# A change to a kernel

A Trainium2 kernel in raw Bass. Each change is traced through the code before it is run; then its result is given, and at the end why.

## The inputs

From the reference program:

~~~python
D_MODEL = 1024
BATCH = 1
SEQ = 128
DEPTH = 2
DEC_BATCH = 1
DEC_SEQ = 512
PAST_LEN = 128
GRID_W = 64
N_EVEN = (DEPTH + 1) // 2
N_ODD = DEPTH // 2
RET_WIDTH = 3 * D_MODEL // 4
RET_DV = 128
RET_HEADS = RET_WIDTH // RET_DV
RET_DK = 128
RET_CHUNK = 128
ROPE_BASE = 10000.0
FNET_WIDTH = D_MODEL // 4
FNET_GROUPS = 4
FNET_GDIM = FNET_WIDTH // FNET_GROUPS
AB_IN = 2 * RET_HEADS * RET_DK + 2 * RET_WIDTH + FNET_WIDTH
AB_MIX = RET_WIDTH + FNET_WIDTH
CONV_K = 31
PEER_HEADS = 8
PEER_NKEYS = 128
PEER_EXPERTS = PEER_NKEYS * PEER_NKEYS
PEER_TOPK = 16
PEER_DQ = 256
PEER_DQH = PEER_DQ // 2
PEER_BLOCK = 128
EPS = 1e-6
GN_EPS = 1e-5
kernel_name = "hybrid_retention_fnet_conformer_peer_diffusion_step"
F32 = jnp.float32
_drawn_inputs = setup_inputs
def setup_inputs(seed: int = 0) -> dict:
    key = jax.random.key(seed)
    ks = jax.random.split(key, 32)
    def nrm(k, shape, scale):
        return jax.random.normal(k, shape, F32) * scale
    D = D_MODEL
    decay_base = jnp.asarray(np.log(2.0 ** (5.0 + np.arange(RET_HEADS)) - 1.0), F32)
    return {
        "x_prompt": nrm(ks[0], (BATCH, SEQ, D), 1.0),
        "x_sample": nrm(ks[1], (DEC_BATCH, DEC_SEQ, D), 1.0),
        "state_ret_fwd": nrm(ks[2], (DEC_BATCH, N_EVEN, RET_HEADS, RET_DK, RET_DV), 1.0),
        "state_ret_bwd": nrm(ks[3], (DEC_BATCH, N_EVEN, RET_HEADS, RET_DK, RET_DV), 1.0),
        "c": nrm(ks[4], (DEC_BATCH, D), 1.0),
        "c_ctx": nrm(ks[5], (D,), 1.0),
        "norm_gain": 1.0 + nrm(ks[6], (DEPTH, 2, D), 0.02),
        "final_gain": 1.0 + nrm(ks[7], (D,), 0.02),
        "ada_w": nrm(ks[8], (DEPTH, D, 6 * D), 0.5 * D ** -0.5),
        "ada_b": nrm(ks[9], (DEPTH, 6 * D), 0.02),
        "ab_w_in": nrm(ks[10], (N_EVEN, D, AB_IN), D ** -0.5),
        "ab_w_out": nrm(ks[11], (N_EVEN, AB_MIX, D), AB_MIX ** -0.5),
        "ret_decay_fwd": decay_base[None, :] + nrm(ks[12], (N_EVEN, RET_HEADS), 0.05),
        "ret_decay_bwd": decay_base[None, :] + nrm(ks[13], (N_EVEN, RET_HEADS), 0.05),
        "conv_w_in": nrm(ks[14], (N_ODD, D, 2 * D), D ** -0.5),
        "conv_dw_w": nrm(ks[15], (N_ODD, CONV_K, D), CONV_K ** -0.5),
        "conv_dw_b": nrm(ks[16], (N_ODD, D), 0.02),
        "conv_ln_g": 1.0 + nrm(ks[17], (N_ODD, D), 0.02),
        "conv_ln_b": nrm(ks[18], (N_ODD, D), 0.02),
        "conv_w_out": nrm(ks[19], (N_ODD, D, D), D ** -0.5),
        "peer_w_q": nrm(ks[20], (DEPTH, D, PEER_HEADS * PEER_DQ), D ** -0.5),
        "peer_sub_keys": nrm(ks[21], (DEPTH, PEER_HEADS, 2, PEER_NKEYS, PEER_DQH), PEER_DQH ** -0.5),
        "peer_u": nrm(ks[22], (DEPTH, PEER_EXPERTS, D), D ** -0.5),
        "peer_v": nrm(ks[23], (DEPTH, PEER_EXPERTS, D), PEER_HEADS ** -0.5),
    }
def setup_inputs(seed=0):
    import zlib
    import numpy as np
    out = dict(_drawn_inputs(seed))
    spreads = {}
    factors = {'final_gain': 2.87, 'conv_dw_b': 6.812, 'conv_ln_g': 8.0, 'conv_ln_b': 8.0}
    for name, (base, spread) in spreads.items():
        noise = np.random.default_rng([zlib.crc32(name.encode()), seed]).standard_normal(out[name].shape)
        drawn = base * np.exp(spread * noise) if base else spread * noise
        out[name] = __import__('jax').numpy.asarray(drawn.astype(out[name].dtype))
    for name, factor in factors.items():
        out[name] = (out[name] * factor).astype(out[name].dtype)
    return out
~~~

## The kernel

This version passes the check below. Parts that the changes do not touch are left out, as marked.

~~~python
from contextlib import ExitStack
import numpy as np
import concourse.bass as bass
from concourse import mybir
F32 = mybir.dt.float32
U32 = mybir.dt.uint32
ALU = mybir.AluOpType
ACT = mybir.ActivationFunctionType
AX = mybir.AxisListType
P = 128
D = 1024
KT = D // P
BLOCKS = 5
LATENT = BLOCKS - 1
T = BLOCKS * P
HEADS = 6
DK = 128
GRID_W = 64
RW = HEADS * DK
HALF = RW // 2
TAPS = 31
PAD = TAPS // 2
UW = (P + 2 * PAD) + (LATENT * P + 2 * PAD)
YW = UW - 2 * PAD
LAT_Y = P + 2 * PAD
PHEADS = 8
TOPK = 16
NKEYS = 128
EXPERTS = NKEYS * NKEYS
AHEAD = 2
U_RING, V_RING = 4, 8
QC = 2 * P
ADA2 = 6 * D // QC
PE_TILES = 2
NQ = BLOCKS * PHEADS
LATE = PHEADS - AHEAD
EPS = 1e-6
GN_EPS = 1e-5
LOWEST = -3.0e38
LAYERS = 2
C_IDENT, C_IOTA, C_POS = 0, 128, 144
C_REL, C_MASK = 148, 404
C_ROPE = 660
C_DFTF = C_ROPE + 2 * LATENT * 64
C_DFTP = C_DFTF + 256
C_KEEP = C_REL
C_ALL = C_DFTP + 256
def constants():
    c = np.zeros((P, C_ALL), np.float32)
# ... lines 50 to 52 left out
    c[:, C_POS:C_POS + 4] = np.stack([p + 1, P - 1 - p, P - p, p], 1)
    rel = p[None, :] - p[:, None]
    c[:, C_REL:C_REL + P] = np.maximum(rel, 0)
    c[:, C_REL + P:C_REL + 2 * P] = np.maximum(-rel, 0)
# ... lines 57 to 60 left out
    tok = np.arange(LATENT * P).reshape(LATENT, P)
    for half, pos in enumerate((tok // GRID_W, tok % GRID_W)):
        ang = pos.astype(np.float32)[:, :, None] * freqs
        for which, fn in enumerate((np.cos, np.sin)):
            for b in range(LATENT):
                at = C_ROPE + which * LATENT * 64 + b * 64 + half * nf
                c[:, at:at + nf] = fn(ang[b])
    g = 64
# ... lines 69 to 79 left out
    m = m.reshape(2, LATENT, P, n).transpose(2, 0, 1, 3)
    return c, np.ascontiguousarray(m.astype(np.float32))
class Count:
    def __init__(self, sem):
        self.sem, self.base, self.n = sem, 0, 0
    def mark(self, ins):
        ins.then_inc(self.sem, 1)
        self.n += 1
        return self.n
    def now(self):
        return self.base + self.n
    def loop(self, base):
        self.base, self.n = base, 0
def apart(eng, passed, sem, value):
    eng.wait_ge(sem, value)
    eng.sem_inc(passed, 1)
def program(nc, x_in, cond_t, norm_gain, final_gain, ada_w, ada_b, ada_fix_in, ab_w_in, ab_w_out, decays, states,
            conv_w_in, conv_cols, conv_w_out, peer_w_q, keys_t, peer_u, peer_v, const, dft,
            y_out, new_states, mod_rows):
    ctx = ExitStack()
    with ctx:
        def sb(name, shape, dt=F32):
            return ctx.enter_context(nc.sbuf_tensor(name, shape, dt))
        def sem(name):
            return ctx.enter_context(nc.semaphore(name))
        def per_stage(name, n):
            return [sem(f"{name}{i}") for i in range(n)]
        x = sb("x", [P, BLOCKS, D])
        work = sb("work", [P, 5120 + (NQ + AHEAD) * 256])
        hT_t = sb("hT", [P, KT * T])
        bc = sb("bc", [P, 6, D])
# ... lines 111 to 119 left out
        bank = ctx.enter_context(nc.psum_tensor("bank", [P, 8, 512], F32))
# ... lines 121 to 158 left out
        XI_F, ZETA_F, XI_B, ZETA_B = range(4)
# ... lines 160 to 176 left out
        keys = bcf[:, 2 * (NQ + AHEAD) * TOPK:2 * (NQ + AHEAD) * TOPK + (PHEADS + AHEAD) * 256]
        wide_w = [ring[:, i * KT * QC:(i + 1) * KT * QC].rearrange("p (k n) -> p k n", k=KT) for i in range(2)]
# ... lines 179 to 213 left out
        h_ready = per_stage("h_ready", 4)
# ... lines 215 to 243 left out
        out_taken = per_stage("out_taken", LAYERS)
        early_sums = sem("early_sums")
        early_taken = sem("early_taken")
        wq_sums = per_stage("wq_sums", LAYERS); q_ready = per_stage("q_ready", LAYERS)
        keys_in = per_stage("keys_in", LAYERS)
        more_keys_in = sem("more_keys_in")
        q_head = per_stage("q_head", LAYERS); scores = per_stage("scores", LAYERS)
        top_ready = per_stage("top_ready", LAYERS); exp_ready = per_stage("exp_ready", LAYERS)
        scores_read = per_stage("scores_read", LAYERS)
        idx_ready = per_stage("idx_ready", LAYERS); idx_staged = per_stage("idx_staged", 2)
        w_in = per_stage("w_in", 2)
        u_in = per_stage("u_in", U_RING); v_in = per_stage("v_in", V_RING)
        u_free = per_stage("u_free", LAYERS); v_free = per_stage("v_free", LAYERS)
# ... lines 257 to 259 left out
        block_out = per_stage("block_out", LAYERS)
        passed_v = sem("passed_v"); passed_a = sem("passed_a"); passed_p = sem("passed_p")
        y_ready = sem("y_ready"); y_stored = sem("y_stored")
        def tall(w, c0, n):
            return w[:, c0:c0 + n].rearrange("(k p) n -> p k n", p=P)
        def slot(s, n):
            return ring[:, s * 4096:s * 4096 + KT * n].rearrange("p (k n) -> p k n", k=KT)
        chunks = []
        def chunk(parts, s, done, after=None):
            chunks.append((parts, s, done, after))
            return len(chunks) - 1
        CH = 512
        ADA = 6 * D // CH
        ada_c = [chunk([(slot(c % 4, CH), tall(ada_w[0], c * CH, CH))], c % 4, (ada_sums, c + 1)) for c in range(ADA)]
        ab_c = [chunk([(slot(c % 2, HALF), tall(ab_w_in, c * HALF, HALF))], c % 2, (proj, 5 * c + 5))
                for c in range(8)]
        f_c = chunk([(slot(0, 256), tall(ab_w_in, 8 * HALF, 256))], 0, (f_proj, 2))
        dft_c = chunk([(ring[:, 4096:8192].rearrange("p (w b n) -> p w b n", w=2, b=LATENT), dft)], 1, (fseq_sums, 1))
        wo0_c = [chunk([(slot(c, CH), tall(ab_w_out, c * CH, CH))], c, (out_sums[0], 2 * BLOCKS - 1 + c)) for c in range(2)]
        cin_c = [chunk([(slot(c, CH)[:, :, 256 * i:256 * i + 256], tall(conv_w_in, i * D + 256 * c, 256))
                        for i in range(2)], c, (glu_sums, 2 * c + 2),
                       (ab_in[2], 64)) for c in range(4)]
        before_cin = cin_c[0]
        wo1_c = [chunk([(slot(2 + c, CH), tall(conv_w_out, c * CH, CH))], 2 + c, (out_sums[1], 2 * BLOCKS - 1 + c)) for c in range(2)]
        landed_at, so_far = [], [0] * 4
        for parts, s, _, _ in chunks:
            so_far[s] += 16 * len(parts)
            landed_at.append((slot_in[s], so_far[s]))
        def arrived(eng, c):
            eng.wait_ge(*landed_at[c])
        items = [(c, b) for c in range(8) for b in range(BLOCKS)]
        takes, na, nv = [], 0, 0
# ... lines 292 to 300 left out
                 ("a", 2), ("u", 6), ("a", 3), ("u", 7), ("a", 4)]
        norms_before = [0, 1, 1 + BLOCKS, 2 + BLOCKS, 2 + 2 * BLOCKS]
        segs = [(0, P, 0, PAD, 0), (P, LATENT * P, LAT_Y, P + 3 * PAD, 1)]
        def heads3(ap):
            return ap.rearrange("p (b h i) -> p b h i", b=2, h=3)
        def banks3(b0):
            return bank[:, b0:b0 + 2, 0:HALF].rearrange("p b (h i) -> p b h i", h=3)
        def wide(ap, n=DK):
            return ap.rearrange("p (b h) -> p b h", b=2).unsqueeze(3).to_broadcast([P, 2, 3, n])
        def peer_loops(eng, l, two_heads):
            ada = "ada" if l == 0 else None
            pairs = PHEADS // 2
            def block_of(b, what, last_what):
                two_heads(b, 0, what, True)
                with eng.Fori(1, pairs - 1) as h2:
                    two_heads(b, h2, what, False)
                two_heads(b, pairs - 1, last_what, False)
            block_of(0, "early", "late")
            block_of(1, "late", ada)
            with eng.Fori(2, BLOCKS - (l == 0)) as b:
                two_heads(b, 0, ada, True)
                with eng.Fori(1, pairs) as h2:
                    two_heads(b, h2, ada, False)
            if l == 0:
                block_of(BLOCKS - 1, ada, None)
        def part(i, n):
            return slice(i * n, (i + 1) * n) if isinstance(i, int) else bass.ds(i * n, n)
        block = ctx.enter_context(nc.Block())
        @block.sync
        def _(sp):
            def peer_weights(l):
                sp.wait_ge(*((out_sums[0], 2 * BLOCKS - 1), (glu_sums, 2))[l])
                def w_q(h, par):
                    src = tall(peer_w_q[l], h * QC, QC) if isinstance(h, int) else \
                        peer_w_q[l][:, bass.ds(h * QC, QC)].rearrange("(k p) n -> p k n", p=P)
                    sp.dma_start(wide_w[par], src).then_inc(w_in[par], 16)
                for h in range(4):
                    if h >= 2:
                        sp.wait_ge(early_sums, l * PHEADS + h - 1)
                    w_q(h, h % 2)
                sp.wait_ge(h_ready[2 * l + 1], BLOCKS)
                sp.dma_start(keys[:, AHEAD * 256:PHEADS * 256], keys_t[l][:, AHEAD * 256:]).then_inc(more_keys_in, 16)
                sp.dma_start(keys[:, PHEADS * 256:], keys_t[l][:, 0:AHEAD * 256]).then_inc(more_keys_in, 16)
                with sp.Fori(2, PHEADS // 2) as h2:
                    for par in range(2):
                        sp.wait_ge(early_sums, h2 * 2 + par + (l * PHEADS - 1))
                        w_q(h2 * 2 + par, par)
                for h in range(2):
                    sp.wait_ge(early_sums, (l + 1) * PHEADS - 1 + h)
                    w_q(h, h)
                with sp.Fori(1, PHEADS // 2) as h2:
                    for par in range(2):
                        h = h2 * 2 + par
                        sp.wait_ge(wq_sums[l], h * 2 - 2)
                        w_q(h, par)
                if l == 1:
                    return
                sp.wait_ge(wq_sums[0], 2 * PHEADS)
                for j in range(2):
                    sp.dma_start(wide_w[j], tall(ada_w[1], j * QC, QC)).then_inc(w_in[j], 16)
                with sp.Fori(1, ADA2 // 2) as j2:
                    for par in range(2):
                        j = j2 * 2 + par
                        sp.wait_ge(ada2_sums, j - 1)
                        sp.dma_start(wide_w[par], ada_w[1][:, bass.ds(j * QC, QC)].rearrange("(k p) n -> p k n", p=P))\
                            .then_inc(w_in[par], 16)
                        sp.wait_ge(ada2_raw, j)
                        sp.dma_start(mod_rows[1][:, bass.ds(j * QC - 2 * QC, QC)], ada_raw[par]).then_inc(ada2_out[par], 16)
                for par in range(2):
                    j = ADA2 - 2 + par
                    sp.wait_ge(ada2_raw, j + 2)
                    sp.dma_start(mod_rows[1][:, j * QC:(j + 1) * QC], ada_raw[par]).then_inc(ada2_out[par], 16)
                for par in range(2):
                    sp.wait_ge(ada2_out[par], 16 * (ADA2 // 2 + 1))
                sp.dma_start(ada_fix[:, 0, :], mod_rows[1].rearrange("c (r n) -> (c r) n", n=P)).then_inc(ada2_in, 16)
                sp.dma_start(ada_fix[:, 1:4, :], ada_fix_in.rearrange("a p n -> p a n")).then_inc(ada2_in, 16)
            last_in_slot = {}
            for c, (parts, s, done, after) in enumerate(chunks):
                if c == before_cin:
                    peer_weights(0)
# ... lines 381 to 384 left out
                last_in_slot[s] = c
                for dst, src in parts:
                    sp.dma_start(dst, src).then_inc(slot_in[s], 16)
            peer_weights(1)
            for b in range(BLOCKS):
# ... lines 390 to 394 left out
        def _(pool):
            def load(dst, src, s):
                nc.gpsimd.dma_start(dst, src).then_inc(s, 16)
            load(cond, cond_t, cond_in)
            load(rows, ada_b[0:1, :].to_broadcast([2, 6 * D]), loaded)
# ... lines 400 to 405 left out
            def norm_rows(s):
                l, sub = s // 2, s % 2
                for kind in range(2):
                    for i, r in enumerate((3 * sub + 1, 3 * sub)):
                        load(bc[:, 2 * kind + i, :], mod_rows[l, kind:kind + 1, r * D:(r + 1) * D].to_broadcast([P, D]), ab_in[s])
            def gate_rows(s):
                l, sub = s // 2, s % 2
                for kind in range(2):
                    r = 3 * sub + 2
                    load(bc[:, 4 + kind, :], mod_rows[l, kind:kind + 1, r * D:(r + 1) * D].to_broadcast([P, D]), gate_in[s])
            for i, at in enumerate((slice(0, 2 * D), slice(2 * D, 6 * D))):
                pool.wait_ge(rows_ready, i + 1)
                nc.gpsimd.dma_start(mod_rows[0][:, at], rows[:, at]).then_inc(rows_out, 16)
                pool.wait_ge(rows_out, 16 * (i + 1))
                (norm_rows, gate_rows)[i](0)
            pool.wait_ge(h_ready[0], BLOCKS)
            for dst, i in ((s_f, 0), (s_b[:, LATENT - 1, :], 1)):
                load(dst.rearrange("p (h e) -> p h e", h=HEADS), states[i].rearrange("h d e -> d h e"), states_in)
# ... lines 424 to 432 left out
            for l in range(LAYERS):
                if l == 1:
# ... lines 435 to 443 left out
                    norm_rows(3)
                pool.wait_ge(h_ready[2 * l + 1], 1)
                load(keys[:, 0:AHEAD * 256], keys_t[l][:, 0:AHEAD * 256], keys_in[l])
                if l == 0:
                    pool.wait_ge(x_done[0], BLOCKS)
                    gate_rows(1)
                    pool.wait_ge(out_sums[0], 2 * BLOCKS)
                def gather(n, par, table, rows_, free, landed, which):
                    idx = idx_cur[:, which, par, :]
                    nc.gpsimd.tensor_copy(idx, idx_all[:, part(n, TOPK)]).then_inc(idx_staged[which], 1)
                    apart(pool, passed_p, idx_staged[which], l * NQ + n + 1)
                    for k in range(TOPK):
                        apart(pool, passed_p, free[l], n * TOPK + k + 1 + (TOPK - V_RING if which else 0))
                        nc.gpsimd.indirect_dma_start(
                            rows_[k % len(rows_)], None, table,
                            bass.IndirectOffsetOnAxis(ap=idx[:, k:k + 1], axis=0),
                        ).then_inc(landed[k % len(rows_)], 16)
                def gather_u(n, par):
                    apart(pool, passed_p, idx_ready[l], n + 1)
                    gather(n, par, peer_u, u_rows, u_free, u_in, 0)
                def gather_v(n, par):
                    gather(n, par, peer_v, v_rows, v_free, v_in, 1)
                gather_u(0, 0)
                if l == 1:
                    pool.wait_ge(x_done[2], BLOCKS)
                    gate_rows(3)
                    pool.wait_ge(out_sums[1], 2 * BLOCKS)
                with pool.Fori(0, NQ // 2 - 1) as n2:
                    for par in range(2):
                        gather_u(n2 * 2 + par + 1, 1 - par)
# ... lines 474 to 476 left out
                if l == 1:
                    pool.wait_ge(scores[1], NQ + AHEAD)
                    load(bc[:, 3, :], final_gain.to_broadcast([P, D]), ab_in[4])
                gather_v(NQ - 1, 1)
        @block.tensor
        def _(pe):
            def mm(out, lhsT, rhs, start, stop, **kw):
                return nc.tensor.matmul(out, lhsT, rhs, start=start, stop=stop, **kw)
            pe.wait_ge(cond_ready, 1)
            for c in range(ADA):
# ... lines 487 to 492 left out
            def turn(s):
                for b in range(BLOCKS):
                    pe.wait_ge(h_ready[s], b + 1)
                    if b >= 4:
                        pe.wait_ge(hT_ready[s], b - 3)
                    b0 = 2 * (b % 4)
                    for k in range(KT):
                        last = nc.tensor.transpose(bank[:, b0 + k // 4, (k % 4) * P:(k % 4 + 1) * P],
                                                   h_tok[:, b, k * P:(k + 1) * P], ident)
                    last.then_inc(h_turned[s], 1)
                pe.wait_ge(hT_ready[s], BLOCKS)
            def project_out(l, b, cs, banks):
                for c in range(2):
                    if b == 0:
                        arrived(pe, cs[c])
                    for k in range(KT):
                        last = mm(bank[:, banks[c], :], hT[:, k, b * P:(b + 1) * P], slot(2 * l + c, CH)[:, k, :],
                                  k == 0, k == KT - 1)
                    last.then_inc(out_sums[l], 1)
            def peer(l, out):
                s = 2 * l + 1
                def turn_block(b):
                    pe.wait_ge(h_ready[s], b + 1)
                    if b:
                        pe.wait_ge(hT_ready[s], b)
                    for k in range(KT):
                        last = nc.tensor.transpose(bank[:, 6 + k // 4, (k % 4) * P:(k % 4 + 1) * P],
                                                   h_tok[:, b, k * P:(k + 1) * P], ident)
                    last.then_inc(h_turned[s], 1)
                def early(h, par):
                    pe.wait_ge(w_in[par], (h + (2 - par)) * 8 + l * (2 * PHEADS + ADA2) * 8)
                    if not isinstance(h, int) or h:
                        pe.wait_ge(q_head[l], h)
                    for half in range(2):
                        for k in range(KT):
                            last = mm(bank[:, 5, half * P:(half + 1) * P], wide_w[par][:, k, half * P:(half + 1) * P],
                                      hT[:, k, 0:P], k == 0, k == KT - 1)
                    last.then_inc(early_sums, 1)
                def late(h, par):
                    pe.wait_ge(w_in[par], (h + PHEADS + (2 - par)) * 8 + l * (2 * PHEADS + ADA2) * 8)
                    if h == 0:
                        pe.wait_ge(hT_ready[s], BLOCKS)
                    for half in range(2):
                        if h:
                            pe.wait_ge(q_ready[l], h * 2 + half - 1)
                        for k in range(KT):
                            last = mm(bank[:, (2, 6)[half], :], wide_w[par][:, k, half * P:(half + 1) * P],
                                      hT[:, k, P:T], k == 0, k == KT - 1)
                        last.then_inc(wq_sums[l], 1)
                def ada_chunk(j, par):
                    pe.wait_ge(w_in[par], (j + (2 - par)) * 8 + 2 * PHEADS * 8)
                    pe.wait_ge(ada2_raw, j + 1)
                    for k in range(KT):
                        last = mm(bank[0:2, 7, 0:QC], cond[:, k, :], wide_w[par][:, k, :], k == 0, k == KT - 1)
                    last.then_inc(ada2_sums, 1)
                def score(h):
                    for s in range(2):
                        last = mm(bank[:, 4, s * P:(s + 1) * P], qcur[:, s, :],
                                  keys[:, bass.ds(h * 256 + s * P, P)] if not isinstance(h, int)
                                  else keys[:, h * 256 + s * P:h * 256 + (s + 1) * P], True, True)
                    last.then_inc(scores[l], 1)
                def second_scores():
                    pe.wait_ge(q_head[l], 2)
                    pe.wait_ge(scores_read[l], 1)
                    score(1)
# ... lines 558 to 560 left out
                pe.wait_ge(hT_ready[s], 1)
                early(0, 0)
                pe.wait_ge(keys_in[l], 16)
                pe.wait_ge(q_head[l], 1)
                score(0)
                if l == 0:
                    turn_block(1)
                early(1, 1)
                out(2)
                if l == 1:
# ... lines 571 to 577 left out
                turn_block(4)
                if l == 0:
                    second_scores()
                pe.wait_ge(out_taken[l], 2 * BLOCKS)
                pe.wait_ge(more_keys_in, 32 * (l + 1))
                def open_block(b):
                    pe.wait_ge(block_out[l], b + 1)
                    for i in range(8):
                        mm(bank[:, i // 4, (i % 4) * P:(i % 4 + 1) * P], zero_t[:, :], ident, i % 4 == 0, False,
                           skip_group_check=True)
                def front(b, h, par, what):
                    n = b * PHEADS + h
                    if what == "early":
                        early(h + AHEAD, par)
                    if what == "late":
                        late(n - LATE, par)
                    pe.wait_ge(q_head[l], n + AHEAD + 1)
                    pe.wait_ge(scores_read[l], n + AHEAD)
                    score(h + AHEAD)
                    if what == "ada":
                        ada_chunk(n - LATE - PHEADS, par)
                def sums(b, h):
                    n = b * PHEADS + h
                    for k in range(TOPK):
                        pe.wait_ge(diag_ready[l], n * TOPK + k + 1)
                        pe.wait_ge(v_in[k % V_RING], (l * NQ * 2 + n * 2 + k // V_RING + 1) * 16)
                        for half in range(2):
                            last = mm(bank[:, half, :], diag[:, k, :],
                                      v_rows[k % V_RING][:, half * 512:(half + 1) * 512], False, False,
                                      skip_group_check=True)
                        last.then_inc(v_free[l], 1)
                def two_heads(b, h2, what, opens=False, next_front=True):
                    for par in range(2):
                        h = h2 * 2 + par
                        if par == 0:
                            front(b, h + 1, 1, what[0])
                        elif next_front:
                            front(*((b + 1, 0) if isinstance(h, int) and h == PHEADS - 1 else (b, h + 1)), 0, what[1])
                        if opens and par == 0:
                            open_block(b)
                        sums(b, h)
                ada = "ada" if l == 0 else None
                def what_at(n):
                    return "early" if n < LATE else "late" if n < LATE + PHEADS else ada if n < LATE + PHEADS + ADA2 else None
                def whats(b, h2):
                    n = b * PHEADS + 2 * h2
                    return what_at(n + 1), what_at(n + 2)
                front(0, 0, 0, "early")
                for b in range(2):
                    for h2 in range(PHEADS // 2):
                        two_heads(b, h2, whats(b, h2), opens=h2 == 0)
                with pe.Fori(2, BLOCKS - 1) as b:
                    two_heads(b, 0, (ada, ada), opens=True)
                    with pe.Fori(1, PHEADS // 2 - 1) as h2:
                        two_heads(b, h2, (ada, ada))
                    two_heads(b, PHEADS // 2 - 1, (ada, ada))
                for h2 in range(PHEADS // 2):
                    two_heads(BLOCKS - 1, h2, whats(BLOCKS - 1, h2), opens=h2 == 0, next_front=h2 < PHEADS // 2 - 1)
            pe.wait_ge(ada_taken, ADA)
            turn(0)
            def project(i):
                c, b = items[i]
                if b == 0:
                    arrived(pe, ab_c[c])
                if i >= 4:
                    pe.wait_ge(*takes[i - 4])
                for k in range(KT):
                    last = mm(bank[:, i % 4, 0:HALF], hT[:, k, b * P:(b + 1) * P], slot(c % 2, HALF)[:, k, :],
                              k == 0, k == KT - 1)
                last.then_inc(proj, 1)
            def turn_qk(i):
                c, b = items[i]
                pe.wait_ge(*takes[i])
                if i >= 4:
                    pe.wait_ge(qkT_ready, i - 3)
                src = rot[i % 2] if c < 2 else k_tok[:, b, (c - 2) * HALF:(c - 1) * HALF]
                for h in range(3):
                    last = nc.tensor.transpose(bank[:, 4 + i % 4, h * P:(h + 1) * P], src[:, h * P:(h + 1) * P], ident)
                last.then_inc(qk_turned, 1)
            for i in range(len(items)):
# ... lines 658 to 671 left out
            for b in range(BLOCKS):
                pe.wait_ge(fT_ready, 2)
                for c in range(2):
                    last = mm(bank[:, b, c * 256:(c + 1) * 256] if b < 4 else bank[:, 4, c * 256:(c + 1) * 256],
                              fT[:, c, b * P:(b + 1) * P], dft_p[:, 0:256], True, True)
                last.then_inc(fmix_sums, 1)
            pe.wait_ge(fmix_ready, BLOCKS)
# ... lines 679 to 687 left out
            pe.wait_ge(fseq_ready, 1)
            for what, j in order:
                if what == "u":
                    b = updates[j][1]
                    pe.wait_ge(kz_ready, j + 1)
# ... lines 693 to 696 left out
                    for h in range(HEADS):
                        last = mm(bank[:, h // 3, (h % 3) * P:(h % 3 + 1) * P], kz[j % 2][:, h * P:(h + 1) * P],
                                  v_tok[:, b, h * P:(h + 1) * P], True, True)
                    last.then_inc(upd_sums, 1)
                    continue
# ... lines 702 to 709 left out
                for h in range(HEADS):
                    last = mm(bank[:, h // 3, (h % 3) * P:(h % 3 + 1) * P], kT[:, h, tok], qT[:, h, tok], True, True)
                last.then_inc(att_sums, 1)
                if b:
                    for h in range(HEADS):
                        at = slice((h % 3) * P, (h % 3 + 1) * P)
                        mm(bank[:, 4 + h // 3, at], qT[:, h, tok], s_f[:, h * P:(h + 1) * P], True, True)
                        mm(bank[:, 6 + h // 3, at], qT[:, h, tok], s_b[:, b - 1, h * P:(h + 1) * P], True, True)
                pe.wait_ge(att_ready, b + 1)
# ... lines 719 to 731 left out
            project_out(0, LATENT, wo0_c, (0, 1))
            peer(0, lambda b: None)
            turn(2)
            for f in range(KT):
# ... lines 736 to 769 left out
            def out1(b):
                pe.wait_ge(swish_ready, KT * (1 + min(b, 1)))
                if b >= 2:
                    pe.wait_ge(out_taken[1], 2 * b - 2)
                project_out(1, b, wo1_c, (b % 2 * 2, b % 2 * 2 + 1))
            peer(1, out1)
        @block.scalar
        def _(act):
            def f(out, in_, func=ACT.Copy, **kw):
                return nc.scalar.activation(out, in_, func, **kw)
            act.wait_ge(cond_in, 16)
            f(cond, cond, ACT.Silu).then_inc(cond_ready, 1)
# ... lines 782 to 796 left out
            def square(s, b):
                if s:
                    act.wait_ge(x_done[s - 1], b + 1)
                dst = h_tok[:, b, :] if s < 4 else peer_out[:, b, :]
                return f(dst, x[:, b, :], ACT.Square, accum_out=tok_ss[:, b:b + 1])
            def norm(s):
                for b in range(LATENT if s else 0, BLOCKS):
                    last = square(s, b)
                last.then_inc(squares, 1)
                act.wait_ge(mean_sq, norms_before[s] + 1)
                f(tok_rs[:, 0:BLOCKS], tok_ss[:, 0:BLOCKS], ACT.Sqrt).then_inc(roots, 1)
            def norm_block(s, b):
                act.wait_ge(x_done[s - 1], b + 1)
                f(h_tok[:, b, :], x[:, b, :], ACT.Square, accum_out=tok_ss[:, b:b + 1]).then_inc(squares, 1)
                act.wait_ge(mean_sq, norms_before[s] + b + 1)
                f(tok_rs[:, b:b + 1], tok_ss[:, b:b + 1], ACT.Sqrt).then_inc(roots, 1)
            def take_turned(s, blocks=range(BLOCKS)):
                for b in blocks:
                    act.wait_ge(h_turned[s], b + 1)
                    b0 = 6 if s % 2 else 2 * (b % 4)
                    f(hT[:, :, b * P:(b + 1) * P], bank[:, b0:b0 + 2, :].rearrange("p b (k t) -> p (b k) t", k=4))\
                        .then_inc(hT_ready[s], 1)
            def peer(l):
                s = 2 * l + 1
                q4 = qP[:, 0:NQ * 256].rearrange("p (b f t) -> p b f t", b=BLOCKS, f=2 * PHEADS)
                def take_early(h):
                    apart(act, passed_a, early_sums, l * PHEADS + h + 1)
                    f(qP[:, part(h, 256)], bank[:, 5, 0:256]).then_inc(early_taken, 1)
                    apart(act, passed_a, early_taken, l * PHEADS + h + 1)
                def take_late(h):
                    for half in range(2):
                        apart(act, passed_a, wq_sums[l], h * 2 + half + 1)
                        ft = h * 2 + half
                        at = slice(ft, ft + 1) if isinstance(ft, int) else bass.ds(ft, 1)
                        f(q4[:, 1:BLOCKS, at, :], bank[:, (2, 6)[half], :].rearrange("p (b o t) -> p b o t", b=4, o=1))\
                            .then_inc(q_ready[l], 1)
                    apart(act, passed_a, q_ready[l], h * 2 + 2)
                def head_in(m):
                    f(qcur[:, :, :].rearrange("p s t -> p (s t)"), qP[:, part(m, 256)]).then_inc(q_head[l], 1)
                def soft(m):
                    apart(act, passed_a, top_ready[l], m + 1)
                    f(top_e, top_v, ACT.Exp, bias=top_n, accum_out=top_s).then_inc(exp_ready[l], 1)
                def first_query(m):
                    take_early(m)
                    if m:
                        act.wait_ge(scores[l], m)
                    head_in(m)
                norm_block(s, 0)
                norm_block(s, 1)
# ... lines 846 to 860 left out
                    first_query(1)
                    soft(0)
                    take_turned(s, [1])
                    norm_block(s, 2)
                    take_turned(s, [2])
                    norm_block(s, 3)
                    soft(1)
                    norm_block(s, 4)
                    take_turned(s, [3, 4])
                def two_heads(b, h2, what, first):
                    for par in range(2):
                        n = b * PHEADS + h2 * 2 + par
                        if what == "early":
                            take_early(n + AHEAD)
                        if what == "late":
                            take_late(n - LATE)
                        if what is None and l == 0:
                            apart(act, passed_a, ada2_raw, ADA2 + 1)
                        apart(act, passed_a, scores[l], n + AHEAD)
                        head_in(n + AHEAD)
                        if what == "ada":
                            j = n - LATE - PHEADS
                            apart(act, passed_a, ada2_out[par], j * 8 + (16 - 8 * par))
                            apart(act, passed_a, ada2_sums, j + 1)
                            f(ada_raw[par], bank[0:2, 7, 0:QC]).then_inc(ada2_raw, 1)
                        apart(act, passed_a, u_free[l], U_RING + (n + 1) * TOPK)
                        f(act16, dots[:, par, :], ACT.Gelu_apprx_tanh).then_inc(gelu_ready[l], 1)
                        soft(n + AHEAD)
                        apart(act, passed_a, wgt_ready[l], n + 1)
                        for k in range(TOPK):
                            act.wait_ge(v_free[l], n * TOPK + k + 1)
                            f(diag[:, k, :], ident, scale=wgt[:, k:k + 1]).then_inc(diag_ready[l], 1)
                        if first and par == 0 and not (isinstance(b, int) and b == 0):
                            close(b - 1)
                def close(b):
                    apart(act, passed_a, v_free[l], TOPK + (b + 1) * PHEADS * TOPK)
                    f(peer_out[:, part(b, 1), :].rearrange("p b d -> p (b d)"),
                      bank[:, 0:2, :].rearrange("p b d -> p (b d)")).then_inc(block_out[l], 1)
                peer_loops(act, l, two_heads)
                for b in range(LATENT):
                    last = square(2 * l + 2, b)
# ... lines 902 to 985 left out
        def _(v):
            def step(ins):
                dve.mark(ins)
                v.wait_ge(dve.sem, dve.now())
# ... lines 990 to 993 left out
            v.wait_ge(dec_e, 1)
            v.tensor_scalar(dec_t[2], dec_t[1], 1.0, None, ALU.add).then_inc(dec_u, 1)
            v.wait_ge(dec_u, 1)
            ctmp, rtmp = stat[:, 76:88], dec_t[0]
# ... lines 998 to 1012 left out
            def rsqrt_mean(s, b0=0, b1=BLOCKS):
                n = norms_before[s] + (b0 > 0 if s == 4 else b0) + 1
                v.wait_ge(squares, n)
                v.tensor_scalar(tok_ss[:, b0:b1], tok_ss[:, b0:b1], 1.0 / D, EPS, ALU.mult, ALU.add).then_inc(mean_sq, 1)
                v.wait_ge(roots, n)
                step(v.reciprocal(tok_rs[:, b0:b1], tok_rs[:, b0:b1]))
            def modulated(s, b):
                kind = min(b, 1)
                step(v.scalar_tensor_tensor(out=h_tok[:, b, :], in0=x[:, b, :], scalar=tok_rs[:, b:b + 1],
                                            in1=bc[:, 2 * kind, :], op0=ALU.mult, op1=ALU.mult))
                v.tensor_tensor(h_tok[:, b, :], h_tok[:, b, :], bc[:, 2 * kind + 1, :], ALU.add).then_inc(h_ready[s], 1)
            def final(b0, b1):
                rsqrt_mean(4, b0, b1)
                v.wait_ge(ab_in[4], 16)
                for b in range(b0, b1):
                    v.scalar_tensor_tensor(out=peer_out[:, b, :], in0=x[:, b, :], scalar=tok_rs[:, b:b + 1],
                                           in1=bc[:, 3, :], op0=ALU.mult, op1=ALU.mult).then_inc(y_ready, 1)
            def norm(s):
                rsqrt_mean(s)
                v.wait_ge(ab_in[s], 64)
                for b in range(BLOCKS):
                    modulated(s, b)
            def gated(b):
                return v_tok[:, b, 0:CH], gates[:, b, 0:CH]
            def gate_projection(b):
                if b == 0:
                    v.wait_ge(gate_in[0], 32)
                v.wait_ge(ret_turned, b + 1)
                for c in range(2):
                    v.wait_ge(out_sums[0], 2 * b + c + 1)
                    v.tensor_tensor(gated(b)[c], bank[:, c, :], bc[:, 4 + min(b, 1), c * CH:(c + 1) * CH], ALU.mult)\
                        .then_inc(out_taken[0], 1)
                v.wait_ge(out_taken[0], 2 * b + 2)
            def add_gated(b):
                for c in range(2):
                    xs = x[:, b, c * CH:(c + 1) * CH]
                    ins = v.tensor_tensor(xs, xs, gated(b)[c], ALU.add)
                    if c == 1:
                        ins.then_inc(x_done[0], 1)
                        v.wait_ge(x_done[0], b + 1)
                    else:
                        dve.mark(ins)
# ... lines 1055 to 1070 left out
            def peer(l):
# ... lines 1072 to 1078 left out
                def settle():
                    apart(v, passed_v, own.sem, own.now())
# ... lines 1081 to 1137 left out
                def norm_block(b):
                    if l == 1:
                        add_projection(b)
                    elif b == LATENT:
                        gate_projection(b)
                        add_gated(b)
                    rsqrt_mean(2 * l + 1, b, b + 1)
                    if b == 0:
                        v.wait_ge(ab_in[2 * l + 1], 64)
                    modulated(2 * l + 1, b)
                def dot(n, par, b, k):
                    row = u_rows[k % U_RING]
                    v.scalar_tensor_tensor(out=row, in0=row, scalar=1.0,
                                           in1=h_tok[:, (slice(b, b + 1) if isinstance(b, int) else bass.ds(b, 1)), :]
                                           .rearrange("p b d -> p (b d)"),
                                           op0=ALU.mult, op1=ALU.mult,
                                           accum_out=dots[:, par, k:k + 1]).then_inc(u_free[l], 1)
                def dots_of(n, par, b, ks):
                    for k in ks:
                        apart(v, passed_v, u_in[k % U_RING],
                              ((l * NQ + n) * (TOPK // U_RING) + k // U_RING + 1) * 16)
                        dot(n, par, b, k)
# ... lines 1160 to 1180 left out
                per = (before - 1) // AHEAD
                def two_heads(b, h2, what, first):
                    for par in range(2):
                        n = b * PHEADS + h2 * 2 + par
                        own.loop(n * per + before)
                        first_head = isinstance(n, int) and n == 0
                        dots_of(n, par, b, range(done if first_head else 0, TOPK))
                        apart(v, passed_v, gelu_ready[l], n + 1)
                        v.tensor_tensor(wgt, act16, g_all[:, part(n, TOPK)], ALU.mult).then_inc(wgt_ready[l], 1)
                        choose(n + AHEAD)
                        assert own.n == per
# ... lines 1192 to 1254 left out
            def scaled_k(j):
                d, b = updates[j]
                if j >= 2:
                    v.wait_ge(upd_sums, j - 1)
                z = xi_zeta[:, ZETA_F if d == "f" else ZETA_B, :].unsqueeze(2).to_broadcast([P, HEADS, DK])
                v.tensor_tensor(kz[j % 2].rearrange("p (h e) -> p h e", h=HEADS),
                                k_tok[:, b, :].rearrange("p (h e) -> p h e", h=HEADS), z, ALU.mult).then_inc(kz_ready, 1)
# ... lines 1262 to 1319 left out
            def glu(f):
                v.wait_ge(sig_ready, f + 1)
                for t0, n, _, u0, kind in segs:
                    last = v.tensor_tensor(u_pad[:, f, u0:u0 + n], bank[:, 4 * (f % 2) + kind, 0:n],
                                           sig[f % 2][:, t0:t0 + n], ALU.mult)
                    if kind == 0:
                        dve.mark(last)
                last.then_inc(u_ready, 1)
# ... lines 1328 to 1372 left out
_INS = ["x_in", "cond_t", "norm_gain", "final_gain", "ada_w", "ada_b", "ada_fix_in", "ab_w_in", "ab_w_out", "decays", "states",
        "conv_w_in", "conv_cols", "conv_w_out", "peer_w_q", "keys_t", "peer_u", "peer_v", "const", "dft"]
def kernel(**a):
# ... lines 1376 to 1381 left out
    fixes = [np.tile(np.concatenate(v), 2).reshape(-1, P) for v in
             ([none, ones, none, none, ones, none], [ones, g[0], ones, ones, g[1], ones])]
    feature = lambda w: w.reshape(-1, KT, P).transpose(2, 1, 0)
    laid = {
# ... lines 1386 to 1389 left out
        "ada_fix_in": np.stack([np.tile(a["ada_b"][1].reshape(-1, P), (2, 1)), *fixes]).reshape(3, 2 * 48, P),
# ... lines 1391 to 1403 left out
    for name in _INS:
        w = np.ascontiguousarray(laid[name])
        arrays[f"in_{name}"] = w
        args.append(nc.dram_tensor(f"in_{name}", w.shape, mybir.dt.from_np(w.dtype), kind="ExternalInput").ap())
    y = nc.dram_tensor("out_y", (T, D), F32, kind="ExternalOutput").ap()
    st = nc.dram_tensor("out_states", (2, HEADS, DK, DK), F32, kind="ExternalOutput").ap()
    mod = nc.dram_tensor("mod_rows", (LAYERS, 2, 6 * D), F32, kind="Internal").ap()
# ... lines 1411 to 1415 left out
~~~

## The check

Each version is built for the chip and then run in the instruction-level simulator with its race detector on. The run must end, and the outputs must be finite and agree with the reference within bounds. A version can fail by a data race, a semaphore race, a deadlock, NaN or inf, wrong values, a read of memory that it has not written, or a refusal by the build. The simulator fills memory that was never written with NaN and refuses most reads of bytes that still belong to an earlier tile.

## Change 1, to the kernel above

~~~diff
--- before.py
+++ after.py
@@ -34,6 +34,8 @@
 PE_TILES = 2
 NQ = BLOCKS * PHEADS
 LATE = PHEADS - AHEAD
+SPLIT = 4
+WQ = PHEADS + SPLIT
 EPS = 1e-6
 GN_EPS = 1e-5
 LOWEST = -3.0e38
@@ -310,19 +312,21 @@
         def peer_loops(eng, l, two_heads):
             ada = "ada" if l == 0 else None
             pairs = PHEADS // 2
-            def block_of(b, what, last_what):
-                two_heads(b, 0, what, True)
-                with eng.Fori(1, pairs - 1) as h2:
-                    two_heads(b, h2, what, False)
-                two_heads(b, pairs - 1, last_what, False)
-            block_of(0, "early", "late")
-            block_of(1, "late", ada)
+            two_heads(0, 0, "early", True)
+            with eng.Fori(1, pairs - 1) as h2:
+                two_heads(0, h2, "both", False)
+            two_heads(0, pairs - 1, "late", False)
+            two_heads(1, 0, "late", True)
+            with eng.Fori(1, pairs) as h2:
+                two_heads(1, h2, ada, False)
             with eng.Fori(2, BLOCKS - (l == 0)) as b:
                 two_heads(b, 0, ada, True)
                 with eng.Fori(1, pairs) as h2:
                     two_heads(b, h2, ada, False)
             if l == 0:
-                block_of(BLOCKS - 1, ada, None)
+                two_heads(BLOCKS - 1, 0, ada, True)
+                with eng.Fori(1, pairs) as h2:
+                    two_heads(BLOCKS - 1, h2, None, False)
         def part(i, n):
             return slice(i * n, (i + 1) * n) if isinstance(i, int) else bass.ds(i * n, n)
         block = ctx.enter_context(nc.Block())
@@ -330,29 +334,16 @@
         def _(sp):
             def peer_weights(l):
                 sp.wait_ge(*((out_sums[0], 2 * BLOCKS - 1), (glu_sums, 2))[l])
-                def w_q(h, par):
-                    src = tall(peer_w_q[l], h * QC, QC) if isinstance(h, int) else \
-                        peer_w_q[l][:, bass.ds(h * QC, QC)].rearrange("(k p) n -> p k n", p=P)
-                    sp.dma_start(wide_w[par], src).then_inc(w_in[par], 16)
-                for h in range(4):
-                    if h >= 2:
-                        sp.wait_ge(early_sums, l * PHEADS + h - 1)
-                    w_q(h, h % 2)
-                sp.wait_ge(h_ready[2 * l + 1], BLOCKS)
-                sp.dma_start(keys[:, AHEAD * 256:PHEADS * 256], keys_t[l][:, AHEAD * 256:]).then_inc(more_keys_in, 16)
-                sp.dma_start(keys[:, PHEADS * 256:], keys_t[l][:, 0:AHEAD * 256]).then_inc(more_keys_in, 16)
-                with sp.Fori(2, PHEADS // 2) as h2:
-                    for par in range(2):
-                        sp.wait_ge(early_sums, h2 * 2 + par + (l * PHEADS - 1))
-                        w_q(h2 * 2 + par, par)
-                for h in range(2):
-                    sp.wait_ge(early_sums, (l + 1) * PHEADS - 1 + h)
-                    w_q(h, h)
-                with sp.Fori(1, PHEADS // 2) as h2:
-                    for par in range(2):
-                        h = h2 * 2 + par
-                        sp.wait_ge(wq_sums[l], h * 2 - 2)
-                        w_q(h, par)
+                for i, h in enumerate([*range(PHEADS), *range(SPLIT)]):
+                    if 2 <= i < 2 + SPLIT:
+                        sp.wait_ge(early_sums, l * PHEADS + i - 1)
+                    elif i >= 2 + SPLIT:
+                        sp.wait_ge(wq_sums[l], 2 * (i - 1 - SPLIT))
+                    if i == 4:
+                        sp.wait_ge(h_ready[2 * l + 1], BLOCKS)
+                        sp.dma_start(keys[:, AHEAD * 256:PHEADS * 256], keys_t[l][:, AHEAD * 256:]).then_inc(more_keys_in, 16)
+                        sp.dma_start(keys[:, PHEADS * 256:], keys_t[l][:, 0:AHEAD * 256]).then_inc(more_keys_in, 16)
+                    sp.dma_start(wide_w[i % 2], tall(peer_w_q[l], h * QC, QC)).then_inc(w_in[i % 2], 16)
                 if l == 1:
                     return
                 sp.wait_ge(wq_sums[0], 2 * PHEADS)
@@ -520,7 +511,7 @@
                                                    h_tok[:, b, k * P:(k + 1) * P], ident)
                     last.then_inc(h_turned[s], 1)
                 def early(h, par):
-                    pe.wait_ge(w_in[par], (h + (2 - par)) * 8 + l * (2 * PHEADS + ADA2) * 8)
+                    pe.wait_ge(w_in[par], (h + (2 - par)) * 8 + l * (WQ + ADA2) * 8)
                     if not isinstance(h, int) or h:
                         pe.wait_ge(q_head[l], h)
                     for half in range(2):
@@ -528,19 +519,20 @@
                             last = mm(bank[:, 5, half * P:(half + 1) * P], wide_w[par][:, k, half * P:(half + 1) * P],
                                       hT[:, k, 0:P], k == 0, k == KT - 1)
                     last.then_inc(early_sums, 1)
-                def late(h, par):
-                    pe.wait_ge(w_in[par], (h + PHEADS + (2 - par)) * 8 + l * (2 * PHEADS + ADA2) * 8)
-                    if h == 0:
+                def late(i, par):
+                    if i >= LATE - AHEAD:
+                        pe.wait_ge(w_in[par], (i + SPLIT + (2 - par)) * 8 + l * (WQ + ADA2) * 8)
+                    if i == 0:
                         pe.wait_ge(hT_ready[s], BLOCKS)
                     for half in range(2):
-                        if h:
-                            pe.wait_ge(q_ready[l], h * 2 + half - 1)
+                        if i:
+                            pe.wait_ge(q_ready[l], i * 2 + half - 1)
                         for k in range(KT):
                             last = mm(bank[:, (2, 6)[half], :], wide_w[par][:, k, half * P:(half + 1) * P],
                                       hT[:, k, P:T], k == 0, k == KT - 1)
                         last.then_inc(wq_sums[l], 1)
                 def ada_chunk(j, par):
-                    pe.wait_ge(w_in[par], (j + (2 - par)) * 8 + 2 * PHEADS * 8)
+                    pe.wait_ge(w_in[par], (j + (2 - par)) * 8 + WQ * 8)
                     pe.wait_ge(ada2_raw, j + 1)
                     for k in range(KT):
                         last = mm(bank[0:2, 7, 0:QC], cond[:, k, :], wide_w[par][:, k, :], k == 0, k == KT - 1)
@@ -587,15 +579,17 @@
                            skip_group_check=True)
                 def front(b, h, par, what):
                     n = b * PHEADS + h
-                    if what == "early":
+                    if what in ("early", "both"):
                         early(h + AHEAD, par)
                     if what == "late":
-                        late(n - LATE, par)
+                        late(n - AHEAD, par)
                     pe.wait_ge(q_head[l], n + AHEAD + 1)
                     pe.wait_ge(scores_read[l], n + AHEAD)
                     score(h + AHEAD)
+                    if what == "both":
+                        late(n - AHEAD, par)
                     if what == "ada":
-                        ada_chunk(n - LATE - PHEADS, par)
+                        ada_chunk(n - LATE - SPLIT, par)
                 def sums(b, h):
                     n = b * PHEADS + h
                     for k in range(TOPK):
@@ -618,7 +612,8 @@
                         sums(b, h)
                 ada = "ada" if l == 0 else None
                 def what_at(n):
-                    return "early" if n < LATE else "late" if n < LATE + PHEADS else ada if n < LATE + PHEADS + ADA2 else None
+                    return ("early" if n < SPLIT - AHEAD else "both" if n < LATE else "late" if n < LATE + SPLIT else
+                            ada if n < LATE + SPLIT + ADA2 else None)
                 def whats(b, h2):
                     n = b * PHEADS + 2 * h2
                     return what_at(n + 1), what_at(n + 2)
@@ -823,14 +818,14 @@
                     apart(act, passed_a, early_sums, l * PHEADS + h + 1)
                     f(qP[:, part(h, 256)], bank[:, 5, 0:256]).then_inc(early_taken, 1)
                     apart(act, passed_a, early_taken, l * PHEADS + h + 1)
-                def take_late(h):
+                def take_late(i, h):
                     for half in range(2):
-                        apart(act, passed_a, wq_sums[l], h * 2 + half + 1)
+                        apart(act, passed_a, wq_sums[l], i * 2 + half + 1)
                         ft = h * 2 + half
                         at = slice(ft, ft + 1) if isinstance(ft, int) else bass.ds(ft, 1)
                         f(q4[:, 1:BLOCKS, at, :], bank[:, (2, 6)[half], :].rearrange("p (b o t) -> p b o t", b=4, o=1))\
                             .then_inc(q_ready[l], 1)
-                    apart(act, passed_a, q_ready[l], h * 2 + 2)
+                    apart(act, passed_a, q_ready[l], i * 2 + 2)
                 def head_in(m):
                     f(qcur[:, :, :].rearrange("p s t -> p (s t)"), qP[:, part(m, 256)]).then_inc(q_head[l], 1)
                 def soft(m):
@@ -870,21 +865,23 @@
                 def two_heads(b, h2, what, first):
                     for par in range(2):
                         n = b * PHEADS + h2 * 2 + par
-                        if what == "early":
+                        if what in ("early", "both"):
                             take_early(n + AHEAD)
                         if what == "late":
-                            take_late(n - LATE)
+                            take_late(n - AHEAD, n - LATE)
                         if what is None and l == 0:
                             apart(act, passed_a, ada2_raw, ADA2 + 1)
                         apart(act, passed_a, scores[l], n + AHEAD)
                         head_in(n + AHEAD)
                         if what == "ada":
-                            j = n - LATE - PHEADS
+                            j = n - LATE - SPLIT
                             apart(act, passed_a, ada2_out[par], j * 8 + (16 - 8 * par))
                             apart(act, passed_a, ada2_sums, j + 1)
                             f(ada_raw[par], bank[0:2, 7, 0:QC]).then_inc(ada2_raw, 1)
                         apart(act, passed_a, u_free[l], U_RING + (n + 1) * TOPK)
                         f(act16, dots[:, par, :], ACT.Gelu_apprx_tanh).then_inc(gelu_ready[l], 1)
+                        if what == "both":
+                            take_late(n - AHEAD, n + AHEAD)
                         soft(n + AHEAD)
                         apart(act, passed_a, wgt_ready[l], n + 1)
                         for k in range(TOPK):
~~~

### Trace

1. The hunks, in order.
- Constants: adds SPLIT = 4 and WQ = 12. ADA2 is 6144/256 = 24 and LATE is 6.
- `peer_loops`: changes which head pairs get early, both, late, ada or None. Used by ACT; its hidden uses are not printed.
- SP `peer_weights`: 12 loads of `peer_w_q` per layer instead of 16, into `wide_w[0..1]`, with `w_in`, `early_sums` and `wq_sums`. The two `keys` DMAs (`more_keys_in`) move inside the loop at i == 4.
- PE `early`, `late`, `ada_chunk`: new `w_in` thresholds, and late is indexed by i. Banks 5, 2, 6 and 7.
- PE `front` and `what_at`: adds "both" and new boundaries.
- ACT `take_late(i, h)`: counts by i, writes head h of `qP`. ACT `two_heads`: adds "both" and new offsets.

2. Do PE and ACT agree on the schedule? On PE, `what_at` gives n = 0, 1 early (heads 2, 3), n = 2..5 both, n = 6..9 late, n = 10..33 ada, and later None. On ACT, pair (0,0) is early, h2 = 1, 2 gives n = 2..5 both, h2 = 3 gives n = 6, 7 late, (1,0) gives n = 8, 9 late, h2 = 1..3 of block 1 gives 10..15 ada, blocks 2 and 3 give 16..31, and block 4 pair 0 gives 32, 33. The rest is None. Layer 1 has ada = None on both sides. They match.

3. Does late pick the right head? For "both", i = n - 2 = 0..3 and ACT's h = n + 2 = 4..7, the same head as `early(h + AHEAD, par)`, with its weights still in `wide_w[par]`. For "late", i = 4..7 and h = n - 6 = 0..3, which are loads 8..11. Agreement holds at both ends.

4. `w_in` thresholds. Each parity receives 6 query loads and, in layer 0, 12 ada loads.
- `early(7, 1)`: 8*8 = 64, the fourth odd load.
- `late(4, 0)`: (4+4+2)*8 = 80, the fifth even load, i = 8.
- `late(7, 1)`: (7+4+1)*8 = 96, the sixth odd load.
- `ada_chunk(0, 0)`: 16 + 96 = 112, the seventh even load.
- Layer 1 base: (12+24)*8 = 288 = 18*16.

For i < 4 late has no wait, but `early` of the same head on PE has already waited for that load. All thresholds are exact.

5. Can a load overwrite weights still in use? Load i replaces load i - 2. For i = 2..5 the wait is `early_sums` >= i - 1, so `early(i-2)` is done; those are heads 0..3, which late reads only from their second load. For i = 6, `wq_sums` >= 2 covers `late(0)`, head 4. For i = 9, the value 8 covers `late(3)`, and for i = 11 the value 12 covers `late(5)`, which used load 9. The ada loads wait for 16. The overwrites are ordered.

6. Moved block: the waits around the `keys` DMAs. Before, the order on SP was:
- load 2 after `early_sums` >= 1 (layer 0);
- load 3 after `early_sums` >= 2;
- `h_ready` wait, both keys DMAs;
- then `early_sums` >= 3 and load 4.

Now at i = 4 the body first runs `sp.wait_ge(early_sums, l * PHEADS + i - 1)`, which is 3 in layer 0. Only afterwards come `sp.wait_ge(h_ready[2 * l + 1], BLOCKS)` and the two DMAs that raise `more_keys_in` to 32. The wait for the third early product has moved ahead of the keys.

7. Who supplies the third increment of `early_sums`? Only `early` marks it, on its last matmul. In PE's `peer(0)` the calls are `early(0, 0)`, then `early(1, 1)`, then `turn_block(4)`, `second_scores()`, `pe.wait_ge(out_taken[l], 2 * BLOCKS)` and `pe.wait_ge(more_keys_in, 32 * (l + 1))`. The third call is `early(2, 0)`, reached through `front(0, 0, 0, "early")`, which stands after the `more_keys_in` wait. So when PE reaches that wait, `early_sums` is at most 2.

8. Does this close a cycle? SP at i = 4 needs `early_sums` = 3. PE needs `more_keys_in` = 32 before it issues `early(2, 0)`. The printed increments of `more_keys_in` are the two DMAs that SP has not reached. PE takes its waits in stream order, so nothing later on PE can run ahead, and SP issues nothing past its own wait. Each waits on the other.

9. Can an unprinted line break it? Lines 558 to 560 and 571 to 577 of PE are left out. The latter are under `if l == 1:`, so they cannot help layer 0. The former come before `early(0, 0)`; an `early(2)` there would make a third product ahead of the first and be repeated by `front(0, 0)`, which would contradict the counts ACT's `take_early` uses (h + 1). A different source for `more_keys_in` would likewise make the exact 32 per layer wrong, as the two DMAs already give 16 + 16. The cycle stands on the printed lines.

10. The remaining places, briefly. Banks 2 and 6 for `late(0)` at n = 2: PE has waited for `hT_ready` = BLOCKS, so ACT's reads of turned blocks in banks 6 and 7 are over, and `out_taken` is 10 before `front`. For i > 0 each bank waits on `q_ready`: `late(1)` half 0 needs 1 and half 1 needs 2. ACT's "both" takes i after the gelu, and PE's next late waits for it. In "both", PE issues `score` before late, and ACT's `head_in` needs only that score's predecessor, so no second cycle appears there. Query columns for block 1 head 0 (m = 8) are read at n = 6, where ACT runs `take_late(4, 0)` just before `head_in(8)`. The new operands have the old shapes and memories.

11. Weighing. The new head numbering, the thresholds and the buffer reuse all hold. The one fault is the keys transfer placed behind `early_sums` >= 3, while PE requires those keys before it can make the third early sum. It does not depend on timing and is met in layer 0 before the first gated head. The forecast is a hang with SP stuck on `early_sums` and PE stuck on `more_keys_in`.

Verdict before the run: it deadlocks (chance of passing: 3 in 100).

### Result

The version deadlocked.

~~~text
DeadlockException: Deadlock detected!
simulate(): machine quiescent with 5 timeline(s) still parked — deadlock:
  Core 0: PE waits for SP, SP waits for PE.
  The program has branches, so an instruction said to be still to come may never run.
  Core 0: PE is stuck at I-3054 (EventSemaphore, just before kernel.py:475): more_keys_in (Sem208) is 0 and must be >= 32. SP I-105 (DMACopy, kernel.py:344) would add 16, but comes 1 instruction after I-104, where SP is stuck; 3 more instructions would add to it.
  Core 0: SP is stuck at I-104 (EventSemaphore, just before kernel.py:344): early_sums (Sem200) is 2 and must be >= 3. PE I-3070 (Matmult, kernel.py:475) would add 1, but comes 16 instructions after I-3054, where PE is stuck; 13 more instructions would add to it.
  Core 0: DVE is stuck at I-13367 (EventSemaphore, just before kernel.py:1186): gelu_ready0 (Sem241) is 0 and must be >= 1. ACT I-9578 (Activation, kernel.py:774) would add 1, but comes 7 instructions after I-9569, where ACT is stuck; 17 more instructions would add to it.
  Core 0: ACT is stuck at I-9569 (EventSemaphore, just before kernel.py:774): early_sums (Sem200) is 2 and must be >= 3. PE I-3070 (Matmult, kernel.py:475) would add 1, but comes 16 instructions after I-3054, where PE is stuck; 13 more instructions would add to it.
  Core 0: PL is stuck at I-412 (EventSemaphore, just before kernel.py:448): u_free0 (Sem237) is 20 and must be >= 21. DVE I-13431 (TensorScalarPtr, kernel.py:1147) would add 1, but comes 46 instructions after I-13367, where DVE is stuck; 271 more instructions would add to it.
~~~

## Trying a fix

Steps 6 to 8 found it: I-104 is SP's `early_sums` >= 3 at i == 4, and I-105 is the first keys DMA behind it. I-3054 is PE's `more_keys_in` >= 32, before I-3070, a matmul of `early(2, 0)`. The keys block must precede that wait.

~~~diff
--- before.py
+++ after.py
@@ -336,12 +336,12 @@
                 sp.wait_ge(*((out_sums[0], 2 * BLOCKS - 1), (glu_sums, 2))[l])
                 for i, h in enumerate([*range(PHEADS), *range(SPLIT)]):
+                    if i == 4:
+                        sp.wait_ge(h_ready[2 * l + 1], BLOCKS)
+                        sp.dma_start(keys[:, AHEAD * 256:PHEADS * 256], keys_t[l][:, AHEAD * 256:]).then_inc(more_keys_in, 16)
+                        sp.dma_start(keys[:, PHEADS * 256:], keys_t[l][:, 0:AHEAD * 256]).then_inc(more_keys_in, 16)
                     if 2 <= i < 2 + SPLIT:
                         sp.wait_ge(early_sums, l * PHEADS + i - 1)
                     elif i >= 2 + SPLIT:
                         sp.wait_ge(wq_sums[l], 2 * (i - 1 - SPLIT))
-                    if i == 4:
-                        sp.wait_ge(h_ready[2 * l + 1], BLOCKS)
-                        sp.dma_start(keys[:, AHEAD * 256:PHEADS * 256], keys_t[l][:, AHEAD * 256:]).then_inc(more_keys_in, 16)
-                        sp.dma_start(keys[:, PHEADS * 256:], keys_t[l][:, 0:AHEAD * 256]).then_inc(more_keys_in, 16)
                     sp.dma_start(wide_w[i % 2], tall(peer_w_q[l], h * QC, QC)).then_inc(w_in[i % 2], 16)
                 if l == 1:
~~~

Both keys DMAs now follow load 3 and the `h_ready` wait, as in the passing kernel, so `more_keys_in` reaches 32 before `early(2, 0)` is needed, in either layer. Load 4 keeps its `early_sums` wait, and no count changes. The remaining risk is a fault hidden behind the hang: the earlier late products, or unprinted lines that rest on the old ada schedule. The printed thresholds and bank reuse agree, so a pass is likely. Chance of passing: 87 in 100.

The patched version passed the check.

The check passed in the simulator, in both layers; the patched version was not run on a chip. The patch cures the fault and keeps every wait. It gives up no part of the change, only the new place of the `keys` block, which is back ahead of load 4's wait on `early_sums`, as before. The one loop serves both layers, so no second place needs mending. In layer 1 `more_keys_in` has to reach 64, not the 32 that the try names for either layer, since PE waits for `32 * (l + 1)`. The fault feared in the forecast did not show.

## Why change 1 failed

Each engine's stream stops at its wait, so a wait can be met only if the increments it needs do not lie behind another wait that itself needs this engine to go on. The rule comes from the code and the message. Before the change, only early sums 1 and 2 preceded the keys on SP, and the wait for the third stood behind them. A chip would hang too (not run); the Trainium skill's page on debugging hangs names unsatisfiable semaphore waits as a usual cause.

The trace in hindsight. The verdict before the run was right, and steps 6 to 8 decided it. The thresholds recount correctly, such as 80, 96, 112 and 288. One argument in step 9 rests on left-out lines: "The latter are under `if l == 1:`, so they cannot help layer 0". Only the first of them is known to be under it; layer 0 must also turn blocks 2 and 3, and no printed call does that, so those lines may hold layer 0 code. The message settles the doubt: `early_sums` is 2 at PE's wait, and I-3070 plus 13 more makes 14, exactly heads 2 to 7 of layer 0 plus 8 of layer 1. Likewise I-105 plus 3 is four `keys` DMAs. The new head schedule, which the hang kept from running, is supported by the pass of the patched version.

To carry over. When a change moves waits or transfers in an issuing engine's stream, for example by folding loops into one, list for each transfer the waits now ahead of it, and check that no increment they need lies, directly or through other engines, behind a wait that needs that same transfer.
